# A change to a kernel

A Trainium2 kernel in Tile for eight cores. Each change is traced through the code before it is run; then its result is given, and at the end why.

## The inputs

From the reference program:

~~~python
D_MODEL = 1024
BATCH = 1
SEQ = 256
DEPTH = 1
CHUNK = 64
N_META = 16
META_PAD = CHUNK - N_META
DN_HEADS = 4
DN_DK = 128
DN_DV = 128
DN_QK = DN_HEADS * DN_DK
DN_VW = DN_HEADS * DN_DV
SHORT_CONV = 4
CONV_CH = 512
CONV_WIDTH = 31
IN_SIZES = (DN_QK, DN_QK, DN_VW, DN_HEADS, DN_HEADS, DN_VW, 2 * CONV_CH)
IN_COLS = int(sum(IN_SIZES))
IN_SPLITS = [int(i) for i in np.cumsum(IN_SIZES)[:-1]]
N_EXPERTS = 32
TOP_K = 4
D_FF = 1024
SWIGLU_LIMIT = 7.0
SWIGLU_ALPHA = 1.702
MOE_BLOCK = 256
EPS = 1e-6
kernel_name = "hybrid_deltanet_conformer_moe_block"
_drawn_inputs = setup_float32
def setup_float32(seed: int = 0) -> dict:
    key = jax.random.key(0)
    ks = jax.random.split(key, 32)
    f32 = jnp.float32
    nrm = lambda k, shape, scale: jax.random.normal(k, shape, f32) * scale
    gain = lambda k, shape: 1.0 + 0.02 * jax.random.normal(k, shape, f32)
    L = DEPTH
    dt0 = jnp.exp(jax.random.uniform(ks[5], (L, DN_HEADS), f32, np.log(1e-3), np.log(1e-1)))
    return {
        'x': nrm(ks[0], (BATCH, SEQ, D_MODEL), 1.0),
        'meta_tokens': nrm(ks[1], (N_META, D_MODEL), 1.0),
        'norm_mix_g': gain(ks[2], (L, D_MODEL)),
        'w_in': nrm(ks[3], (L, D_MODEL, IN_COLS), D_MODEL ** -0.5),
        'conv_qkv_w': nrm(ks[4], (L, SHORT_CONV, 2 * DN_QK + DN_VW), SHORT_CONV ** -0.5),
        'a_log': jnp.log(jax.random.uniform(ks[6], (L, DN_HEADS), f32, 1.0, 16.0)),
        'dt_bias': dt0 + jnp.log(-jnp.expm1(-dt0)),
        'dn_norm_g': gain(ks[7], (L, DN_DV)),
        'w_dn_out': nrm(ks[8], (L, DN_VW, D_MODEL), DN_VW ** -0.5),
        'b_glu': nrm(ks[9], (L, 2 * CONV_CH), 0.02),
        'conv_dw_w': nrm(ks[10], (L, CONV_WIDTH, CONV_CH), CONV_WIDTH ** -0.5),
        'conv_dw_b': nrm(ks[11], (L, CONV_CH), 0.02),
        'conv_ln_g': gain(ks[12], (L, CONV_CH)),
        'conv_ln_b': nrm(ks[13], (L, CONV_CH), 0.02),
        'w_conv_out': nrm(ks[14], (L, CONV_CH, D_MODEL), CONV_CH ** -0.5),
        'b_conv_out': nrm(ks[15], (L, D_MODEL), 0.02),
        'w_merge': nrm(ks[16], (L, D_MODEL, 2 * D_MODEL), D_MODEL ** -0.5),
        'b_merge': nrm(ks[17], (L, 2 * D_MODEL), 0.02),
        'w_out': nrm(ks[18], (L, D_MODEL, D_MODEL), D_MODEL ** -0.5),
        'norm_ffn_g': gain(ks[19], (L, D_MODEL)),
        'w_router': nrm(ks[20], (L, D_MODEL, N_EXPERTS), D_MODEL ** -0.5),
        'b_router': nrm(ks[21], (L, N_EXPERTS), 0.01),
        'w_gate_up': nrm(ks[22], (L, N_EXPERTS, D_MODEL, 2 * D_FF), D_MODEL ** -0.5),
        'b_gate_up': nrm(ks[23], (L, N_EXPERTS, 2 * D_FF), 0.02),
        'w_down': nrm(ks[24], (L, N_EXPERTS, D_FF, D_MODEL), D_FF ** -0.5),
        'b_down': nrm(ks[25], (L, N_EXPERTS, D_MODEL), 0.02),
        'final_norm_g': gain(ks[26], (D_MODEL,)),
    }
def setup_float32(seed=0):
    import zlib
    import numpy as np
    out = dict(_drawn_inputs(seed))
    spreads = {}
    factors = {'dn_norm_g': 4.301,
     'b_glu': 3.033,
     'conv_ln_g': 2.762,
     'conv_ln_b': 3.141,
     'b_merge': 5.569,
     'b_router': 2.792,
     'b_gate_up': 5.457,
     'b_down': 6.285,
     'final_norm_g': 7.873,
     'b_conv_out': 6.085}
    for name, (base, spread) in spreads.items():
        noise = np.random.default_rng([zlib.crc32(name.encode()), seed]).standard_normal(out[name].shape)
        drawn = base * np.exp(spread * noise) if base else spread * noise
        out[name] = __import__('jax').numpy.asarray(drawn.astype(out[name].dtype))
    for name, factor in factors.items():
        out[name] = (out[name] * factor).astype(out[name].dtype)
    return out
def setup_inputs():
    return {k: jnp.asarray(v).astype(jnp.bfloat16) for k, v in setup_float32(0).items()}
~~~

## The kernel

This version passes the check below. Parts that the changes do not touch are left out, as marked.

~~~python
from concourse import mybir
import concourse.bass as bass
BF = mybir.dt.bfloat16
F16 = mybir.dt.float16
F32 = mybir.dt.float32
U32 = mybir.dt.uint32
A = mybir.ActivationFunctionType
OP = mybir.AluOpType
EX = ("core_a", "core_b", "hbm")
HEAD = ("core_a", "core_b")
GROUPS = [list(range(8))]
NSYNC = mybir.DependencyInfo(mybir.DependencyClass.NoSync, mybir.DependencyReason.DATA)
SYNC = mybir.DependencyInfo(mybir.DependencyClass.Sync, mybir.DependencyReason.DATA)
DEPTH_DMA = 4
CAP = 64
def input_shard_spec():
    return {
        "w_gate_up": (None, EX, None, None),
        "b_gate_up": (None, EX, None),
        "w_down": (None, EX, None, None),
        "b_down": (None, EX, None),
        "w_dn_out": (None, None, EX),
# ... lines 23 to 32 left out
def kernel(tc, ins, outs):
    nc = tc.nc
    V, S, T, PL = nc.vector, nc.scalar, nc.tensor, nc.gpsimd
    PSUM = bass.MemoryType.PSUM
# ... lines 37 to 43 left out
    pp = st.enter_context(tc.tile_pool(name="pp", bufs=1))
    we = st.enter_context(tc.tile_pool(name="we", bufs=1))
    evp = st.enter_context(tc.tile_pool(name="evp", bufs=2))
    ps = st.enter_context(tc.tile_pool(name="ps", bufs=1, space=PSUM))
    cnt = [0]
    def psum(tag="ps", dt=F32, w=None):
        cnt[0] += 1
        w = w or (512 if dt == F32 else 1024)
        return ps.tile([128, w], dt, name=f"ps{cnt[0]}", tag=tag, bufs=4 if tag == "ps" else 2)
    def mk(pool, shape, dt, name, **k):
        return pool.tile(shape, dt, name=name, **k)
    tbl = S.preload_act_table_set("natural_log_exp_and_others")
    p2acts = []
    def act2(*a, **k):
        i = S.activation(*a, **k)
        tc.add_manual_dep(i.ins, tbl.ins.name, NSYNC, reason="table order")
        p2acts.append(i)
        return i
    pm = tc.tile_pool(name="pm", bufs=1)
    pmx = pm.__enter__()
    p1 = tc.tile_pool(name="p1", bufs=1)
    p1x = p1.__enter__()
    p0 = tc.tile_pool(name="p0", bufs=1)
# ... lines 67 to 75 left out
    wm_src = ins["w_merge"][0].rearrange("(k p) f -> p k f", p=128)
    def wslice(name, src, off, n, tile=None, lo=0):
        t = tile if tile is not None else mk(p1x, [128, 8, n], BF, name)
        ld(t[:, :, lo:lo + n], src[:, :, bass.ds(off, n)])
        return t
# ... lines 81 to 126 left out
    ld(xo[16:32], ins["x"][0, bass.ds(pid * 16 + 128, 16), :])
    bgu = mk(pp, [128, 2048], BF, "bgu")
    bdn = mk(pp, [128, 1024], BF, "bdn")
    wdn = mk(pmx, [128, 4, 128], BF, "wdn")
    wcv = mk(pmx, [128, 8, 128], BF, "wcv")
    wout = mk(pmx, [128, 1024], BF, "wout")
    wr = mk(pp, [128, 8, 32], BF, "wr")
    def late_loads():
        ld(wdn[:], ins["w_dn_out"][0].rearrange("(h p) f -> p h f", p=128))
        ld(wcv[64:128], ins["w_conv_out"][0].rearrange("(r p) f -> p r f", p=64))
        ld(wout[:], ins["w_out"][0])
        ld(wr[:], ins["w_router"][0].rearrange("(k p) e -> p k e", p=128))
        for e in range(4):
            ld(bgu[32 * e:32 * e + 1], ins["b_gate_up"][0, e:e + 1, :])
            ld(bdn[32 * e:32 * e + 1], ins["b_down"][0, e:e + 1, :])
    gusrc = [ins["w_gate_up"][0, e].rearrange("(k p) f -> p k f", p=128) for e in range(4)]
    dnsrc = [ins["w_down"][0, e].rearrange("(k p) f -> p k f", p=128) for e in range(4)]
    stream = []
    WG, WD = {}, {}
    def wload(tile_ap, src):
        d = nc.sync.dma_start(tile_ap, src)
        if len(stream) >= DEPTH_DMA:
            tc.add_manual_dep(d.ins, stream[-DEPTH_DMA].ins.name, SYNC, reason="pace")
        stream.append(d)
    def load_gu(e, pool, slot):
        WG[e] = []
        for k in range(8):
            t = pool.tile([128, 2048], BF, name=f"wg{e}_{k}", tag=f"wg{slot}_{k}")
            for h in range(2):
                wload(t[:, 1024 * h:1024 * h + 1024], gusrc[e][:, k, 1024 * h:1024 * h + 1024])
            WG[e].append(t)
    def load_dn(e, pool, slot):
        kt = []
        for k in range(4):
            t = pool.tile([128, 2, 1024], BF, name=f"wd{e}_{k}", tag=f"wd{slot}_{k}")
            if e < 3:
                for h in range(2):
                    wload(t[:, h], dnsrc[e][:, 2 * k + h])
            kt.append(t)
        if e == 3:
            for h in range(2):
                for k in range(4):
                    wload(kt[k][:, :, 512 * h:512 * h + 512], dnsrc[e][:, 2 * k:2 * k + 2, 512 * h:512 * h + 512])
        WD[e] = lambda k, h: kt[k // 2][:, k % 2, 512 * h:512 * h + 512]
    load_gu(0, we, 0)
    load_dn(0, we, 0)
    late_loads()
    load_gu(1, we, 1)
    identf = mk(pp, [128, 128], F32, "identf")
    PL.memset(identf[:], 0.0)
    PL.affine_select(out=identf[:], in_=identf[:], compare_op=OP.not_equal, fill=1.0, base=0,
                     pattern=[[-1, 128]], channel_multiplier=1)
    ident = mk(pp, [128, 128], BF, "ident")
    V.tensor_copy(ident[:], identf[:])
    identh = mk(pp, [128, 128], F16, "identh")
    V.tensor_copy(identh[:], identf[:])
    onesb = mk(pp, [128, 128], BF, "onesb")
    V.memset(onesb[:], 1.0)
    onesf = mk(pp, [128, 128], F32, "onesf")
    V.memset(onesf[:], 1.0)
# ... lines 187 to 191 left out
    V.memset(cst[:, 2:3], 1.0)
    def col(r, lo=0, hi=128):
        return vec[lo:hi, r:r + 1]
    warm = psum("fil")
    for i in range(70):
        T.matmul(warm[:, 0:128], lhsT=onesb[:], rhs=onesb[:], start=True, stop=True)
    ss = mk(pp, [128, 4], F32, "ss")
    V.memset(ss[:], 1.0)
# ... lines 200 to 206 left out
    rs = mk(pp, [128, 4], F32, "rs")
    def rsqrt_cols(dst, src, pool_exp, scale, eps):
        V.tensor_scalar(dst, src, scale, eps, op0=OP.mult, op1=OP.add)
        PL.tensor_tensor(dst, dst, pool_exp, op=OP.pow)
# ... lines 211 to 226 left out
    for k in range(8):
# ... lines 228 to 233 left out
        else:
            V.tensor_scalar(hnT[:, k, 16:272], p[:, 0:256], col(R_G1 + k), None, op0=OP.mult)
    def mask(name, pool, pattern_sign, strict, dt=F16):
        m = mk(pool, [128, 128], dt, name)
        PL.memset(m[:], 1.0)
        PL.affine_select(out=m[:], in_=m[:], compare_op=OP.is_gt if strict else OP.is_ge, fill=0.0, base=0,
                         pattern=[[pattern_sign, 128]], channel_multiplier=-pattern_sign)
        return m
# ... lines 242 to 247 left out
    def blockmask(name, s, off):
        m = mk(pmx, [128, 128], F16, name)
        n = 128 // s
        if off == 0:
# ... lines 252 to 254 left out
            PL.affine_select(out=v, in_=v, compare_op=OP.is_ge, fill=0.0, base=s - 1,
                             pattern=[[s, n], [0, s]], channel_multiplier=-1)
        else:
            v = m[:].rearrange("p (b w c) -> p b w c", w=2, c=s)
            n2 = n // 2
            PL.memset(m[:], 0.0)
            PL.affine_select(out=v[:, :, 0], in_=nonesh[:].rearrange("p (b w c) -> p b w c", w=2, c=s)[:, :, 0],
                             compare_op=OP.is_ge, fill=0.0, base=-s, pattern=[[-2 * s, n2], [0, s]],
                             channel_multiplier=1)
            PL.affine_select(out=v[:, :, 0], in_=v[:, :, 0], compare_op=OP.is_ge, fill=0.0, base=2 * s - 1,
                             pattern=[[2 * s, n2], [0, s]], channel_multiplier=-1)
        return m
    bd16 = blockmask("bd16", 16, 0)
    mUb = mk(pmx, [128, 128], F16, "mUb")
# ... lines 269 to 281 left out
    def wide(name, m):
        w_ = mk(pmx, [128, 272], F16, name)
        PL.tensor_copy(w_[:, 0:16], m[:, 112:128])
        PL.tensor_copy(w_[:, 16:272].rearrange("p (c f) -> p c f", c=2), m[:].unsqueeze(1).to_broadcast([128, 2, 128]))
        return w_
    wLs, wUb, wbd = wide("wLs", mLs), wide("wUb", mUb), wide("wbd", bd16)
    wid = wide("wid", identh)
    id2 = mk(pmx, [128, 64], BF, "id2")
    for h in range(2):
        PL.tensor_copy(id2[64 * h:64 * h + 64], ident[64 * h:64 * h + 64, 64 * h:64 * h + 64])
    dw = mk(pmx, [128, 16, 64], BF, "dw")
    iota = mk(pp, [128, 128], F32, "iota")
    PL.iota(iota[:], [[1, 128]], base=-1000, channel_multiplier=0, allow_small_or_imprecise_dtypes=True)
    p0.__exit__(None, None, None)
    p2 = tc.tile_pool(name="p2", bufs=1, reuse_waits="tile")
    p2x = p2.__enter__()
    msched = tc.manual_schedule(engines={mybir.EngineType.PE, mybir.EngineType.DVE, mybir.EngineType.Activation})
    msched.__enter__()
    def proj_part(p, w, k0, k1, ntok):
        for k in range(k0, k1):
            T.matmul(p[:, 0:ntok], lhsT=w(k), rhs=hnT[:, k, 272 - ntok:272], start=(k == 0), stop=(k == 7))
    def proj(w, ntok=272, tag="acc"):
        p = psum(tag)
        proj_part(p, w, 0, 8, ntok)
        return p
    def sigmoid(dst, x):
        act2(dst, x, A.Exp, scale=-1.0)
        act2(dst, dst, A.Ln, bias=1.0)
        act2(dst, dst, A.Exp, scale=-1.0)
    def cols(w, lo=0):
        return lambda k: w[:, k, lo:lo + 128]
    CS = (slice(112, 128), slice(128, 256), slice(256, 384))
    LS = (slice(0, 128), slice(128, 256), slice(256, 384))
    W = slice(112, 384)
    C3, C2 = (0, 1, 2), (1, 2)
    def conv4_pre(n, r):
        xin = mk(p1x, [128, 275], F16, f"xin{n}")
        V.memset(xin[:, 0:3], 0.0)
        d = mk(p1x, [128, 4, 128], BF, f"d{n}")
        for j in range(4):
            V.tensor_scalar(d[:, j], ident[:], col(r + j), None, op0=OP.mult)
        return xin, d
    def conv4_mm(xin, d, tag):
        c = psum(tag)
        for j in range(4):
            T.matmul(c[:, 0:272], lhsT=d[:, j], rhs=xin[:, j:j + 272], start=(j == 0), stop=(j == 3))
        return c
    def v3(t):
        return t[:].rearrange("p (c f) -> p c f", c=3)
    def bc3(m, n=3):
        return m[:].unsqueeze(1).to_broadcast([128, n, 128])
    def mm3(lhs, rhs, chunks=C3, tag="ps"):
        p = psum(tag)
        for c in chunks:
            T.matmul(p[:, CS[c]], lhsT=lhs[:, LS[c]], rhs=rhs[:, CS[c]], start=True, stop=True)
        return p
    def accum(first, second, c):
        p = psum()
        for i in c:
            for n_, (l, r_) in enumerate((first, second)):
                T.matmul(p[:, CS[i]], lhsT=l[:] if l is identh else l[:, LS[i]],
                         rhs=r_[:] if r_ is identh else r_[:, CS[i]], start=(n_ == 0), stop=(n_ == 1))
        return p
    def f16(name, tag):
        return mk(p2x, [128, 384], F16, name, tag=tag)
    B = {}
    def gen():
# ... lines 349 to 385 left out
        cps = psum("fil")
        def taps(lo, hi):
            for j in range(lo, hi):
                T.matmul(cps[64:128, 0:256], lhsT=dw[:, j], rhs=uin[:, 16 + 2 * j:272 + 2 * j],
                         start=(j == 0), stop=(j == 15))
# ... lines 391 to 423 left out
        with tc.collective(replica_groups=GROUPS, shared_outs=[every0[:]], sems=1, stream="c0") as cc:
            inc = cc.remote_dma_broadcast_einops(every0[:], mine0[:], remote_sem=cc.sems[0],
                                                 repeat="R p f -> S p R f")
            cc.wait_inc(cc.sems[0], inc, acquire=[every0[:]])
        S.copy(xinq[:, 3:275], pq[:, 0:272])
        vs = mk(p1x, [128, 272], F16, "vs")
# ... lines 430 to 483 left out
        QKT = mk(p2x, [128, 384], F16, "QKT")
# ... lines 485 to 526 left out
        every2 = evp.tile([128, 8, 256], F16, name="every2", tag="ev")
        B["every2"] = every2
        with tc.collective(replica_groups=GROUPS, shared_outs=[every2[64:128]], sems=1, stream="c2") as cc:
            inc = cc.remote_dma_broadcast_einops(every2[64:128], mine2[64:128], remote_sem=cc.sems[0],
                                                 repeat="R p f -> S p R f")
            cc.wait_inc(cc.sems[0], inc, acquire=[every2[64:128]])
        xTo = mk(pp, [128, 8, 32], BF, "xTo")
        B["xTo"] = xTo
# ... lines 535 to 539 left out
    def tok_mm(src, chunks):
        p = psum("fil", dt=F16)
        for c in chunks:
            cs = slice(128 * c, 128 * c + 128)
            T.transpose(p[:, cs], src[:, cs], identh[:])
        return p
    def tok_copy(p, n, name):
        t = mk(p2x, [128, 384], F16, name)
        S.copy(t[:, 0:128 * n], p[:, 0:128 * n])
        return t
    def warm(n, tag="fil"):
        w_ = psum(tag)
        for _ in range(n):
            T.matmul(w_[:, 0:128], lhsT=onesb[:], rhs=onesb[:], start=True, stop=True)
    pieces = gen()
    def fill(n=1):
        for _ in range(n):
            next(pieces, None)
# ... lines 558 to 637 left out
    X = pads["Xa"]
    V.tensor_tensor(X[:, W], wid[:], D[:, W], op=OP.subtract)
    N = []
# ... lines 641 to 669 left out
    Y = f16("Y3", "Ya")
    S.copy(Y[:, 128:384], pY[:, 128:384])
    X = X3
    fill(1)
    for i in range(3):
# ... lines 675 to 681 left out
        if i < 2:
# ... lines 683 to 685 left out
            Y = Yn
        X = Xn
        fill(1)
    def Xc(c):
        t = X3 if c == 0 else X
        return t[:, 128 * c:128 * c + 128]
# ... lines 692 to 753 left out
    with tc.collective(replica_groups=GROUPS, shared_outs=[every1[:]], sems=1, stream="c1") as cc:
        inc = cc.remote_dma_broadcast_einops(every1[:], mine1[:], remote_sem=cc.sems[0], repeat="R p f -> S p R f")
        cc.wait_inc(cc.sems[0], inc, acquire=[every1[:]])
    for _ in pieces:
        pass
# ... lines 759 to 786 left out
    every3 = evp.tile([128, 8, 256], F16, name="every3", tag="ev")
    with tc.collective(replica_groups=GROUPS, shared_outs=[every3[:]], sems=1, stream="c3") as cc:
        inc = cc.remote_dma_broadcast_einops(every3[:], mine3[:].rearrange("p s b c -> p s (b c)"),
                                             remote_sem=cc.sems[0], rearrange="R p S f -> S p R f")
        cc.wait_inc(cc.sems[0], inc, acquire=[every3[:]])
    p2.__exit__(None, None, None)
    p1.__exit__(None, None, None)
    pm.__exit__(None, None, None)
    pc = st.enter_context(tc.tile_pool(name="pc", bufs=1, reuse_waits="tile"))
# ... lines 796 to 815 left out
    for k in range(8):
        T.matmul(prt[0:32, 0:1], lhsT=hsq[:, 32 * k:32 * k + 32], rhs=onesb[:, 0:1], start=(k == 0), stop=(k == 7))
    rs2 = mk(pp, [32, 1], F32, "rs2")
    rsqrt_cols(rs2[:], prt[0:32, 0:1], neghalf[0:32, 0:1], 1.0 / 1024, 1e-6)
    plg = psum()
    for k in range(8):
        T.matmul(plg[0:32, 0:32], lhsT=hg[:, k], rhs=wrf[:, k], start=(k == 0), stop=(k == 7))
    pht = psum(dt=BF)
    for k in range(8):
        T.transpose(pht[0:32, 128 * k:128 * k + 128], hgb[:, k], ident[:])
    mine4 = mk(pc, [32, 1056], BF, "mine4", tag="mine4")
    lg = mk(pp, [32, 32], F32, "lg")
    V.scalar_tensor_tensor(lg[:], plg[0:32, 0:32], rs2[:], brt[:], op0=OP.mult, op1=OP.add)
    m8 = mk(pp, [32, 8], F32, "m8")
    V.max(m8[:], lg[:])
# ... lines 831 to 837 left out
    V.tensor_tensor(rest[:], rest[:], lg[:], op=OP.not_equal)
    S.activation(mine4[:, 0:512], pht[0:32, 0:512], A.Copy, scale=rs2[:])
    V.tensor_scalar(mine4[:, 512:1024], pht[0:32, 512:1024], rs2[:], None, op0=OP.mult)
    es = mk(pp, [32, 1], F32, "es")
    V.scalar_tensor_tensor(e32[:], e32[:], 1.0, rest[:], op0=OP.mult, op1=OP.mult, accum_out=es[:])
    V.reciprocal(es[:], es[:])
    V.tensor_scalar(mine4[:, 1024:1056], e32[:], es[:], None, op0=OP.mult)
    every4 = mk(pc, [128, 2, 1056], BF, "every4", tag="every4")
    with tc.collective(replica_groups=GROUPS, shared_outs=[every4[:]], sems=1, stream="c4") as cc:
        inc = cc.remote_dma_broadcast_einops(every4[:], mine4[:], remote_sem=cc.sems[0],
                                             repeat="R (t p) f -> S (R p) t f", sizes={"t": 2})
        cc.wait_inc(cc.sems[0], inc, acquire=[every4[:]])
    tbl3 = S.preload_act_table_set("silu_and_others")
    for a in p2acts:
        tc.add_manual_dep(tbl3.ins, a.ins.name, NSYNC, reason="table order")
    warm(50)
    gate = mk(pp, [128, 2, 4], F32, "gate")
    V.tensor_copy(gate[:], every4[:, :, bass.ds(pid * 4 + 1024, 4)])
    msk = mk(pp, [128, 2, 4], BF, "msk")
    V.tensor_scalar(msk[:], gate[:], 0.0, None, op0=OP.is_gt)
    ppos = psum("acc")
    T.matmul(ppos[:, 0:4], lhsT=tri[:], rhs=msk[:, 0], start=True, stop=True)
    T.matmul(ppos[:, 4:8], lhsT=tri[:], rhs=msk[:, 1], start=True, stop=False)
    T.matmul(ppos[:, 4:8], lhsT=onesb[:], rhs=msk[:, 0], start=False, stop=True)
    for t in range(2):
        T.matmul(ppos[:, 8:12], lhsT=onesb[:], rhs=msk[:, t], start=(t == 0), stop=(t == 1))
    warm(24, "ps")
    pm_ = mk(pp, [128, 2, 4], F32, "pm_")
    V.scalar_tensor_tensor(pm_[:].rearrange("p t e -> p (t e)"), msk[:].rearrange("p t e -> p (t e)"), -1000.0,
                           ppos[:, 0:8], op0=OP.mult, op1=OP.add)
    sel = mk(pc, [128, 2, 3, 64], BF, "sel")
    for t in range(2):
        V.tensor_tensor(sel[:, t], iota[:, 0:64].unsqueeze(1).to_broadcast([128, 3, 64]),
                        pm_[:, t, 0:3].unsqueeze(2).to_broadcast([128, 3, 64]), op=OP.is_equal)
    cnt_i = mk(pp, [128, 4], U32, "cnt_i")
    V.tensor_copy(cnt_i[:], ppos[:, 8:12])
    cv = [nc.values_load(cnt_i[0:1, e:e + 1], min_val=0, max_val=256) for e in range(4)]
    sel3 = mk(pc, [128, 2, 128], BF, "sel3")
    sg3 = mk(pc, [128, 2, 128], BF, "sg3")
    selg = mk(pc, [128, 2, 3, 2, 64], BF, "selg")
    for t in range(2):
        V.tensor_scalar(sel3[:, t], iota[:], pm_[:, t, 3:4], None, op0=OP.is_equal)
        for d in range(2):
            PL.tensor_tensor(selg[:, t, :, d], sel[:, t], gate[:, t, 0:3].unsqueeze(2).to_broadcast([128, 3, 64]),
                             op=OP.mult)
        PL.tensor_scalar(sg3[:, t], sel3[:, t], gate[:, t, 3:4], 0.0, op0=OP.mult, op1=OP.add)
    wk2 = st.enter_context(tc.tile_pool(name="wk2", bufs=2))
    po5 = []
    ATL = (mybir.EngineType.PE, mybir.EngineType.Activation, mybir.EngineType.DVE, mybir.EngineType.Pool,
           mybir.EngineType.SP)
    class Job:
        def __init__(self, e, xT, gT):
            self.e, self.xT, self.gT = e, xT, gT
    def gather(b, lo, n, dst, src, tag, eng):
        p = psum(tag)
        m = 4 if n == 128 else 2 if n > 64 else 8
        for i in range(m):
            for t in range(2):
                T.matmul(p[:, n * i:n * i + n], lhsT=every4[:, t, (m * b + i) * 128:(m * b + i + 1) * 128],
                         rhs=src(t), start=(t == 0), stop=(t == 1))
        eng(dst[:, m * b:m * b + m, lo:lo + n], p[:, 0:m * n].rearrange("p (b c) -> p b c", b=m))
    def gate_up(j):
        e = j.e
        j.pg = (psum(), psum())
        for q, p in enumerate(j.pg):
            for h in range(2):
                T.matmul(p[64 * h:64 * h + 64, :], lhsT=onesb[32 * e:32 * e + 1, 0:64],
                         rhs=bgu[32 * e:32 * e + 1, 1024 * q + 512 * h:1024 * q + 512 * h + 512],
                         start=True, stop=False, tile_position=(32 * e, 64 * h))
        for k in range(8):
            for q, p in enumerate(j.pg):
                for h in range(2):
                    T.matmul(p[64 * h:64 * h + 64, :], lhsT=j.xT(k),
                             rhs=WG[e][k][:, 1024 * q + 512 * h:1024 * q + 512 * h + 512],
                             start=False, stop=(k == 7))
    def swiglu(pg, pu_, dst):
        g1 = wk2.tile([128, 512], BF, name="g1", bufs=1)
        V.tensor_scalar(g1[:], pg[:], 7.0, None, op0=OP.min)
        S.activation(dst, g1[:], A.Silu, scale=1.702)
        uc_ = wk2.tile([128, 512], BF, name="uc_", bufs=1)
        V.tensor_scalar(uc_[:], pu_[:], -7.0, 7.0, op0=OP.max, op1=OP.min)
        V.scalar_tensor_tensor(dst, uc_[:], 1.0, dst, op0=OP.add, op1=OP.mult)
    def act_(j):
        j.ac = wk2.tile([128, 512], BF, name="sl", tag="sl")
        swiglu(j.pg[0], j.pg[1], j.ac[:])
    def trans(j):
        pt = psum(dt=BF)
        for b in range(4):
            T.transpose(pt[:, 128 * b:128 * b + 128], j.ac[:, 128 * b:128 * b + 128], ident[:])
        j.aT = wk2.tile([128, 512], BF, name="aT", tag="aT")
        S.activation(j.aT[:], pt[:, 0:512], A.Copy, scale=1.0 / 1.702)
    def down(j):
        e = j.e
        py = psum()
        for h in range(2):
            T.matmul(py[64 * h:64 * h + 64, :], lhsT=onesb[32 * e:32 * e + 1, 0:64],
                     rhs=bdn[32 * e:32 * e + 1, 512 * h:512 * h + 512], start=True, stop=False,
                     tile_position=(32 * e, 64 * h))
        for kk in range(8):
            lo = (kk % 4) * 128 + (kk // 4) * 64
            for h in range(2):
                T.matmul(py[64 * h:64 * h + 64, :], lhsT=j.aT[:, lo:lo + 64], rhs=WD[e](kk, h),
                         start=False, stop=(kk == 7))
        j.yE = wk2.tile([128, 512], BF, name="yE", tag="yE")
        S.copy(j.yE[:], py[:])
    def combine(j, first=False):
        for i in range(4):
            for h in range(2):
                b = i + 4 * h
                T.matmul(po5[b // 2][:, 256 * (b % 2):256 * (b % 2) + 256],
                         lhsT=j.yE[64 * h:64 * h + 64, 128 * i:128 * i + 128], rhs=j.gT(h),
                         start=(first and b % 2 == 0), stop=False, skip_group_check=True)
    def gate_t(dst, src, tag, n=2):
        p = psum(tag, dt=BF)
        for t in range(2):
            T.transpose(p[:, 128 * t:128 * t + 128], src(t), ident[:])
        S.copy(dst.rearrange("p (s t q) -> p t s q", t=2, s=8),
               p[:, 0:256].rearrange("p (t s q) -> p t s q", t=2, s=8))
    sox = mk(pc, [128, 2, 64], BF, "sox")
    sgx = mk(pc, [128, 2, 2, 64], BF, "sgx")
    gx = mk(pc, [128, 256], BF, "gx")
    xx = mk(pc, [128, 8, 64], BF, "xx")
    base = mk(pc, [128, 1], F32, "base")
    def more(e, first):
        with tc.If(cv[e] > first):
            V.memset(base[:], float(first))
            with tc.For_i(first, cv[e], 64):
                for t in range(2):
                    V.tensor_scalar(sox[:, t], iota[:, 0:64], base[:], pm_[:, t, e:e + 1], op0=OP.add, op1=OP.is_equal)
                    V.tensor_scalar(sgx[:, t], sox[:, t].unsqueeze(1).to_broadcast([128, 2, 64]),
                                    gate[:, t, e:e + 1], None, op0=OP.mult)
                gather(0, 0, 64, xx, lambda t: sox[:, t], "ps", V.tensor_copy)
                gate_t(gx[:], lambda t: sgx[:, t].rearrange("p a s -> p (a s)"), "ps")
                j = Job(e, lambda k: xx[:, k], lambda h: gx[64 * h:64 * h + 64])
                gate_up(j)
                act_(j)
                trans(j)
                down(j)
                combine(j)
                V.tensor_scalar(base[:], base[:], 64.0, None, op0=OP.add)
    xe = mk(pc, [128, 8, 192], BF, "xe")
    GT = mk(pc, [128, 3, 256], BF, "GT")
    J = [Job(e, lambda k, e=e: xe[:, k, 64 * e:64 * e + 64], lambda h, e=e: GT[64 * h:64 * h + 64, e])
         for e in range(3)]
    for b in range(4):
        gather(b, 0, 192, xe, lambda t: sel[:, t].rearrange("p e s -> p (e s)"), ("acc", "ps")[b % 2],
               V.tensor_copy if b % 2 else S.copy)
    gate_up(J[0])
    act_(J[0])
    for e in range(3):
        gate_t(GT[:, e], lambda t: selg[:, t, e].rearrange("p a s -> p (a s)"), "acc" if e % 2 else "fil")
    x3 = mk(pc, [128, 8, 128], BF, "x3")
    for b in range(2):
        gather(b, 0, 128, x3, lambda t: sel3[:, t], ("acc", "fil")[b], (S.copy, V.tensor_copy)[b])
    GT3 = mk(pc, [128, 256], BF, "GT3")
    gate_t(GT3[:], lambda t: sg3[:, t], "fil")
    trans(J[0])
    gate_up(J[1])
    act_(J[1])
    down(J[0])
    po5.extend([psum("acc"), psum("acc"), psum("fil"), psum("fil")])
    trans(J[1])
    combine(J[0], True)
    more(0, 64)
    load_gu(3, we, 0)
    load_dn(3, we, 0)
    gate_up(J[2])
    act_(J[2])
    down(J[1])
    trans(J[2])
    combine(J[1])
    more(1, 64)
    down(J[2])
    combine(J[2])
    more(2, 64)
    more(3, 128)
    pg3 = [psum() for _ in range(4)]
    for f in range(4):
        T.matmul(pg3[f][:], lhsT=onesb[96:97, :], rhs=bgu[96:97, 512 * f:512 * f + 512], start=True, stop=False,
                 tile_position=(96, 0))
    for k in range(8):
        for f in range(4):
            T.matmul(pg3[f][:], lhsT=x3[:, k], rhs=WG[3][k][:, 512 * f:512 * f + 512], start=False, stop=(k == 7))
    aT3 = []
    for f in range(2):
        a3 = wk2.tile([128, 512], BF, name="a3", tag="sl")
        swiglu(pg3[f], pg3[2 + f], a3[:])
        pt = psum(dt=BF)
        for b in range(4):
            T.transpose(pt[:, 128 * b:128 * b + 128], a3[:, 128 * b:128 * b + 128], ident[:])
        t3 = wk2.tile([128, 512], BF, name="t3", tag="aT")
        S.activation(t3[:], pt[:, 0:512], A.Copy, scale=1.0 / 1.702)
        aT3 += [t3[:, 128 * b:128 * b + 128] for b in range(4)]
    every5 = []
    for h in range(2):
        py = psum()
        T.matmul(py[:], lhsT=onesb[96:97, :], rhs=bdn[96:97, 512 * h:512 * h + 512], start=True, stop=False,
                 tile_position=(96, 0))
        for k in range(8):
            T.matmul(py[:], lhsT=aT3[k], rhs=WD[3](k, h), start=False, stop=(k == 7))
        y3 = wk2.tile([128, 512], BF, name="y3", tag="yE")
        for i in range(2):
            (S.copy, V.tensor_copy)[i](y3[:, 256 * i:256 * i + 256], py[:, 256 * i:256 * i + 256])
        mine5 = mk(pc, [128, 8, 4, 32], BF, f"mine5{h}")
        for i in range(2):
            for b in range(4 * h + 2 * i, 4 * h + 2 * i + 2):
                T.matmul(po5[b // 2][:, 256 * (b % 2):256 * (b % 2) + 256], lhsT=y3[:, 128 * (b - 4 * h):128 * (b - 4 * h) + 128],
                         rhs=GT3[:], start=False, stop=True, skip_group_check=True)
            (S.copy, V.tensor_copy)[i](mine5[:, :, 2 * i:2 * i + 2].rearrange("p s b c -> p b s c"),
                                       po5[2 * h + i][:].rearrange("p (b s c) -> p b s c", b=2, s=8))
        ev5 = evp.tile([128, 8, 128], BF, name=f"every5{h}", tag="ev")
        every5.append(ev5)
        with tc.collective(replica_groups=GROUPS, shared_outs=[ev5[:]], sems=1, stream=f"c5{h}") as cc:
            inc = cc.remote_dma_broadcast_einops(ev5[:], mine5[:].rearrange("p s b c -> p s (b c)"),
                                                 remote_sem=cc.sems[0], rearrange="R p S f -> S p R f")
            cc.wait_inc(cc.sems[0], inc, acquire=[ev5[:]])
    warm(40, "ps")
    pf = psum()
    for h in range(2):
        for r in range(8):
            T.matmul(pf[:, 128 * h:128 * h + 128], lhsT=ident[:], rhs=every5[h][:, r], start=(r == 0), stop=(r == 7))
    oT = mk(pp, [128, 8, 32], F32, "oT")
    V.tensor_tensor(oT[:], pf[:, 0:256].rearrange("p (k c) -> p k c", k=8), hT[:], op=OP.add)
    fsq = mk(pp, [128, 256], BF, "fsq")
    S.activation(fsq[:], oT[:].rearrange("p k c -> p (k c)"), A.Square)
    og = mk(pp, [128, 8, 32], BF, "og")
    V.tensor_tensor(og[:], oT[:], vec[:, R_GF:R_GF + 8].unsqueeze(2).to_broadcast([128, 8, 32]), op=OP.mult)
    pfs = psum()
    for k in range(8):
        T.matmul(pfs[0:32, 0:1], lhsT=fsq[:, 32 * k:32 * k + 32], rhs=onesb[:, 0:1], start=(k == 0), stop=(k == 7))
    rs6 = mk(pp, [32, 1], F32, "rs6")
    rsqrt_cols(rs6[:], pfs[0:32, 0:1], neghalf[0:32, 0:1], 1.0 / 1024, 1e-6)
    pft = psum(dt=BF)
    for k in range(8):
        T.transpose(pft[0:32, 128 * k:128 * k + 128], og[:, k], ident[:])
    mine6 = [mk(pc, [32, 512], BF, f"mine6{h}") for h in range(2)]
    S.activation(mine6[0][:], pft[0:32, 0:512], A.Copy, scale=rs6[:])
    V.tensor_scalar(mine6[1][:], pft[0:32, 512:1024], rs6[:], None, op0=OP.mult)
    msched.__exit__(None, None, None)
    osrc = outs[0][0].rearrange("(t p) d -> p t d", p=128)
    for h in range(2):
        every6 = mk(pc, [128, 2, 512], BF, f"every6{h}", tag=f"every6{h}")
        with tc.collective(replica_groups=GROUPS, shared_outs=[every6[:]], sems=1, stream=f"c6{h}") as cc:
            inc = cc.remote_dma_broadcast_einops(every6[:], mine6[h][:], remote_sem=cc.sems[0],
                                                 repeat="R (t p) f -> S (R p) t f", sizes={"t": 2})
            cc.wait_inc(cc.sems[0], inc, acquire=[every6[:]])
        (nc.sync, nc.scalar)[h].dma_start(osrc[:, :, 512 * h:512 * h + 512], every6[:])
    st.close()
~~~

## The check

Each version is built for the chip and then run in the instruction-level simulator with its race detector on. The run must end, and the outputs must be finite and agree with the reference within bounds. A version can fail by a data race, a semaphore race, a deadlock, NaN or inf, wrong values, a read of memory that it has not written, or a refusal by the build. The simulator fills memory that was never written with NaN and refuses most reads of bytes that still belong to an earlier tile. Tile gives a tile its slot at its first write; tiles of one tag take their slots in the order in which the code first writes them, while other ready work may be reordered; a deadlock over slots is found when the kernel is built.

## Change 1, to the kernel above

~~~diff
--- before.py
+++ after.py
@@ -159,14 +159,9 @@
         kt = []
         for k in range(4):
             t = pool.tile([128, 2, 1024], BF, name=f"wd{e}_{k}", tag=f"wd{slot}_{k}")
-            if e < 3:
-                for h in range(2):
-                    wload(t[:, h], dnsrc[e][:, 2 * k + h])
+            for h in range(2):
+                wload(t[:, h], dnsrc[e][:, 2 * k + h])
             kt.append(t)
-        if e == 3:
-            for h in range(2):
-                for k in range(4):
-                    wload(kt[k][:, :, 512 * h:512 * h + 512], dnsrc[e][:, 2 * k:2 * k + 2, 512 * h:512 * h + 512])
         WD[e] = lambda k, h: kt[k // 2][:, k % 2, 512 * h:512 * h + 512]
     load_gu(0, we, 0)
     load_dn(0, we, 0)
@@ -290,8 +285,8 @@
     for h in range(2):
         PL.tensor_copy(id2[64 * h:64 * h + 64], ident[64 * h:64 * h + 64, 64 * h:64 * h + 64])
     dw = mk(pmx, [128, 16, 64], BF, "dw")
-    iota = mk(pp, [128, 128], F32, "iota")
-    PL.iota(iota[:], [[1, 128]], base=-1000, channel_multiplier=0, allow_small_or_imprecise_dtypes=True)
+    iota = mk(pp, [128, 64], F32, "iota")
+    PL.iota(iota[:], [[1, 64]], base=-1000, channel_multiplier=0, allow_small_or_imprecise_dtypes=True)
     p0.__exit__(None, None, None)
     p2 = tc.tile_pool(name="p2", bufs=1, reuse_waits="tile")
     p2x = p2.__enter__()
@@ -850,6 +845,8 @@
     tbl3 = S.preload_act_table_set("silu_and_others")
     for a in p2acts:
         tc.add_manual_dep(tbl3.ins, a.ins.name, NSYNC, reason="table order")
+    xx = mk(pc, [128, 8, 64], BF, "xx")
+    PL.memset(xx[:], 0.0)
     warm(50)
     gate = mk(pp, [128, 2, 4], F32, "gate")
     V.tensor_copy(gate[:], every4[:, :, bass.ds(pid * 4 + 1024, 4)])
@@ -865,26 +862,23 @@
     pm_ = mk(pp, [128, 2, 4], F32, "pm_")
     V.scalar_tensor_tensor(pm_[:].rearrange("p t e -> p (t e)"), msk[:].rearrange("p t e -> p (t e)"), -1000.0,
                            ppos[:, 0:8], op0=OP.mult, op1=OP.add)
-    sel = mk(pc, [128, 2, 3, 64], BF, "sel")
+    sel = mk(pc, [128, 2, 4, 64], BF, "sel")
     for t in range(2):
-        V.tensor_tensor(sel[:, t], iota[:, 0:64].unsqueeze(1).to_broadcast([128, 3, 64]),
-                        pm_[:, t, 0:3].unsqueeze(2).to_broadcast([128, 3, 64]), op=OP.is_equal)
+        V.tensor_tensor(sel[:, t], iota[:].unsqueeze(1).to_broadcast([128, 4, 64]),
+                        pm_[:, t].unsqueeze(2).to_broadcast([128, 4, 64]), op=OP.is_equal)
     cnt_i = mk(pp, [128, 4], U32, "cnt_i")
     V.tensor_copy(cnt_i[:], ppos[:, 8:12])
     cv = [nc.values_load(cnt_i[0:1, e:e + 1], min_val=0, max_val=256) for e in range(4)]
-    sel3 = mk(pc, [128, 2, 128], BF, "sel3")
-    sg3 = mk(pc, [128, 2, 128], BF, "sg3")
-    selg = mk(pc, [128, 2, 3, 2, 64], BF, "selg")
-    for t in range(2):
-        V.tensor_scalar(sel3[:, t], iota[:], pm_[:, t, 3:4], None, op0=OP.is_equal)
-        for d in range(2):
-            PL.tensor_tensor(selg[:, t, :, d], sel[:, t], gate[:, t, 0:3].unsqueeze(2).to_broadcast([128, 3, 64]),
-                             op=OP.mult)
-        PL.tensor_scalar(sg3[:, t], sel3[:, t], gate[:, t, 3:4], 0.0, op0=OP.mult, op1=OP.add)
+    po5 = [psum("acc"), psum("acc"), psum("fil"), psum("fil")]
+    for p in po5:
+        T.matmul(p[:], lhsT=onesb[:], rhs=xx[:].rearrange("p a b -> p (a b)"), start=True, stop=False,
+                 skip_group_check=True)
+    selg = mk(pc, [128, 2, 4, 2, 64], BF, "selg")
+    for d in range(2):
+        PL.tensor_tensor(selg[:, :, :, d].rearrange("p t e s -> p (t e) s"),
+                         sel[:].rearrange("p t e s -> p (t e) s"),
+                         gate[:].rearrange("p t e -> p (t e)").unsqueeze(2).to_broadcast([128, 8, 64]), op=OP.mult)
     wk2 = st.enter_context(tc.tile_pool(name="wk2", bufs=2))
-    po5 = []
-    ATL = (mybir.EngineType.PE, mybir.EngineType.Activation, mybir.EngineType.DVE, mybir.EngineType.Pool,
-           mybir.EngineType.SP)
     class Job:
         def __init__(self, e, xT, gT):
             self.e, self.xT, self.gT = e, xT, gT
@@ -940,13 +934,13 @@
                          start=False, stop=(kk == 7))
         j.yE = wk2.tile([128, 512], BF, name="yE", tag="yE")
         S.copy(j.yE[:], py[:])
-    def combine(j, first=False):
+    def combine(j):
         for i in range(4):
             for h in range(2):
                 b = i + 4 * h
                 T.matmul(po5[b // 2][:, 256 * (b % 2):256 * (b % 2) + 256],
                          lhsT=j.yE[64 * h:64 * h + 64, 128 * i:128 * i + 128], rhs=j.gT(h),
-                         start=(first and b % 2 == 0), stop=False, skip_group_check=True)
+                         start=False, stop=False, skip_group_check=True)
     def gate_t(dst, src, tag, n=2):
         p = psum(tag, dt=BF)
         for t in range(2):
@@ -956,106 +950,107 @@
     sox = mk(pc, [128, 2, 64], BF, "sox")
     sgx = mk(pc, [128, 2, 2, 64], BF, "sgx")
     gx = mk(pc, [128, 256], BF, "gx")
-    xx = mk(pc, [128, 8, 64], BF, "xx")
     base = mk(pc, [128, 1], F32, "base")
-    def more(e, first):
-        with tc.If(cv[e] > first):
-            V.memset(base[:], float(first))
-            with tc.For_i(first, cv[e], 64):
-                for t in range(2):
-                    V.tensor_scalar(sox[:, t], iota[:, 0:64], base[:], pm_[:, t, e:e + 1], op0=OP.add, op1=OP.is_equal)
-                    V.tensor_scalar(sgx[:, t], sox[:, t].unsqueeze(1).to_broadcast([128, 2, 64]),
-                                    gate[:, t, e:e + 1], None, op0=OP.mult)
-                gather(0, 0, 64, xx, lambda t: sox[:, t], "ps", V.tensor_copy)
-                gate_t(gx[:], lambda t: sgx[:, t].rearrange("p a s -> p (a s)"), "ps")
-                j = Job(e, lambda k: xx[:, k], lambda h: gx[64 * h:64 * h + 64])
-                gate_up(j)
-                act_(j)
-                trans(j)
-                down(j)
-                combine(j)
+    def more_in(e, first):
+        for t in range(2):
+            V.tensor_scalar(sox[:, t], iota[:], first, pm_[:, t, e:e + 1], op0=OP.add, op1=OP.is_equal)
+        gather(0, 0, 64, xx, lambda t: sox[:, t], "ps", V.tensor_copy)
+        for t in range(2):
+            V.tensor_scalar(sgx[:, t], sox[:, t].unsqueeze(1).to_broadcast([128, 2, 64]), gate[:, t, e:e + 1], None,
+                            op0=OP.mult)
+        gate_t(gx[:], lambda t: sgx[:, t].rearrange("p a s -> p (a s)"), "ps")
+        j = Job(e, lambda k: xx[:, k], lambda h: gx[64 * h:64 * h + 64])
+        gate_up(j)
+        act_(j)
+        return j
+    def more_out(j):
+        trans(j)
+        down(j)
+        combine(j)
+        with tc.If(cv[j.e] > 128):
+            V.memset(base[:], 128.0)
+            with tc.For_i(128, cv[j.e], 64):
+                i = more_in(j.e, base[:])
+                trans(i)
+                down(i)
+                combine(i)
                 V.tensor_scalar(base[:], base[:], 64.0, None, op0=OP.add)
-    xe = mk(pc, [128, 8, 192], BF, "xe")
-    GT = mk(pc, [128, 3, 256], BF, "GT")
+    def more(e):
+        with tc.If(cv[e] > 64):
+            more_out(more_in(e, 64.0))
+    xe = mk(pc, [128, 8, 256], BF, "xe")
+    GT = mk(pc, [128, 4, 256], BF, "GT")
     J = [Job(e, lambda k, e=e: xe[:, k, 64 * e:64 * e + 64], lambda h, e=e: GT[64 * h:64 * h + 64, e])
-         for e in range(3)]
+         for e in range(4)]
     for b in range(4):
-        gather(b, 0, 192, xe, lambda t: sel[:, t].rearrange("p e s -> p (e s)"), ("acc", "ps")[b % 2],
+        gather(b, 0, 256, xe, lambda t: sel[:, t].rearrange("p e s -> p (e s)"), "ps",
                V.tensor_copy if b % 2 else S.copy)
+    more(0)
     gate_up(J[0])
     act_(J[0])
-    for e in range(3):
-        gate_t(GT[:, e], lambda t: selg[:, t, e].rearrange("p a s -> p (a s)"), "acc" if e % 2 else "fil")
-    x3 = mk(pc, [128, 8, 128], BF, "x3")
-    for b in range(2):
-        gather(b, 0, 128, x3, lambda t: sel3[:, t], ("acc", "fil")[b], (S.copy, V.tensor_copy)[b])
-    GT3 = mk(pc, [128, 256], BF, "GT3")
-    gate_t(GT3[:], lambda t: sg3[:, t], "fil")
+    for e in range(4):
+        gate_t(GT[:, e], lambda t: selg[:, t, e].rearrange("p a s -> p (a s)"), "ps")
     trans(J[0])
+    more(1)
     gate_up(J[1])
     act_(J[1])
+    load_gu(3, we, 0)
     down(J[0])
-    po5.extend([psum("acc"), psum("acc"), psum("fil"), psum("fil")])
+    load_dn(3, we, 0)
     trans(J[1])
-    combine(J[0], True)
-    more(0, 64)
-    load_gu(3, we, 0)
-    load_dn(3, we, 0)
+    combine(J[0])
+    more(2)
     gate_up(J[2])
     act_(J[2])
     down(J[1])
     trans(J[2])
     combine(J[1])
-    more(1, 64)
+    with tc.If(cv[3] > 64):
+        j3 = more_in(3, 64.0)
+    gate_up(J[3])
+    act_(J[3])
     down(J[2])
+    trans(J[3])
     combine(J[2])
-    more(2, 64)
-    more(3, 128)
-    pg3 = [psum() for _ in range(4)]
-    for f in range(4):
-        T.matmul(pg3[f][:], lhsT=onesb[96:97, :], rhs=bgu[96:97, 512 * f:512 * f + 512], start=True, stop=False,
-                 tile_position=(96, 0))
-    for k in range(8):
-        for f in range(4):
-            T.matmul(pg3[f][:], lhsT=x3[:, k], rhs=WG[3][k][:, 512 * f:512 * f + 512], start=False, stop=(k == 7))
-    aT3 = []
-    for f in range(2):
-        a3 = wk2.tile([128, 512], BF, name="a3", tag="sl")
-        swiglu(pg3[f], pg3[2 + f], a3[:])
-        pt = psum(dt=BF)
-        for b in range(4):
-            T.transpose(pt[:, 128 * b:128 * b + 128], a3[:, 128 * b:128 * b + 128], ident[:])
-        t3 = wk2.tile([128, 512], BF, name="t3", tag="aT")
-        S.activation(t3[:], pt[:, 0:512], A.Copy, scale=1.0 / 1.702)
-        aT3 += [t3[:, 128 * b:128 * b + 128] for b in range(4)]
+    with tc.If(cv[3] > 64):
+        more_out(j3)
     every5 = []
+    py = psum()
     for h in range(2):
-        py = psum()
-        T.matmul(py[:], lhsT=onesb[96:97, :], rhs=bdn[96:97, 512 * h:512 * h + 512], start=True, stop=False,
-                 tile_position=(96, 0))
-        for k in range(8):
-            T.matmul(py[:], lhsT=aT3[k], rhs=WD[3](k, h), start=False, stop=(k == 7))
-        y3 = wk2.tile([128, 512], BF, name="y3", tag="yE")
-        for i in range(2):
-            (S.copy, V.tensor_copy)[i](y3[:, 256 * i:256 * i + 256], py[:, 256 * i:256 * i + 256])
-        mine5 = mk(pc, [128, 8, 4, 32], BF, f"mine5{h}")
-        for i in range(2):
-            for b in range(4 * h + 2 * i, 4 * h + 2 * i + 2):
-                T.matmul(po5[b // 2][:, 256 * (b % 2):256 * (b % 2) + 256], lhsT=y3[:, 128 * (b - 4 * h):128 * (b - 4 * h) + 128],
-                         rhs=GT3[:], start=False, stop=True, skip_group_check=True)
-            (S.copy, V.tensor_copy)[i](mine5[:, :, 2 * i:2 * i + 2].rearrange("p s b c -> p b s c"),
-                                       po5[2 * h + i][:].rearrange("p (b s c) -> p b s c", b=2, s=8))
-        ev5 = evp.tile([128, 8, 128], BF, name=f"every5{h}", tag="ev")
+        T.matmul(py[64 * h:64 * h + 64, :], lhsT=onesb[96:97, 0:64], rhs=bdn[96:97, 512 * h:512 * h + 512],
+                 start=True, stop=False, tile_position=(96, 64 * h))
+    j = J[3]
+    for kk in range(8):
+        lo = (kk % 4) * 128 + (kk // 4) * 64
+        for h in range(2):
+            T.matmul(py[64 * h:64 * h + 64, :], lhsT=j.aT[:, lo:lo + 64], rhs=WD[3](kk, h), start=False,
+                     stop=(kk == 7))
+    y3 = wk2.tile([128, 512], BF, name="y3", tag="yE")
+    for i in range(2):
+        (S.copy, V.tensor_copy)[i](y3[:, 256 * i:256 * i + 256], py[:, 256 * i:256 * i + 256])
+    mine5 = [mk(pc, [128, 8, 4, 32], BF, f"mine5{i}") for i in range(2)]
+    for i in range(2):
+        for h in range(2):
+            b0 = 4 * h + 2 * i
+            for b in (b0, b0 + 1):
+                T.matmul(po5[b // 2][:, 256 * (b % 2):256 * (b % 2) + 256],
+                         lhsT=y3[64 * h:64 * h + 64, 128 * (b % 4):128 * (b % 4) + 128], rhs=j.gT(h),
+                         start=False, stop=True, skip_group_check=True)
+            (S.copy, V.tensor_copy)[h](mine5[i][:, :, 2 * h:2 * h + 2].rearrange("p s b c -> p b s c"),
+                                       po5[b0 // 2][:].rearrange("p (b s c) -> p b s c", b=2, s=8))
+        ev5 = evp.tile([128, 8, 128], BF, name=f"every5{i}", tag="ev")
         every5.append(ev5)
-        with tc.collective(replica_groups=GROUPS, shared_outs=[ev5[:]], sems=1, stream=f"c5{h}") as cc:
-            inc = cc.remote_dma_broadcast_einops(ev5[:], mine5[:].rearrange("p s b c -> p s (b c)"),
+        with tc.collective(replica_groups=GROUPS, shared_outs=[ev5[:]], sems=1, stream=f"c5{i}") as cc:
+            inc = cc.remote_dma_broadcast_einops(ev5[:], mine5[i][:].rearrange("p s b c -> p s (b c)"),
                                                  remote_sem=cc.sems[0], rearrange="R p S f -> S p R f")
             cc.wait_inc(cc.sems[0], inc, acquire=[ev5[:]])
     warm(40, "ps")
     pf = psum()
-    for h in range(2):
+    pf4 = pf[:, 0:256].rearrange("p (h i c) -> p i h c", h=2, i=2)
+    for i in range(2):
         for r in range(8):
-            T.matmul(pf[:, 128 * h:128 * h + 128], lhsT=ident[:], rhs=every5[h][:, r], start=(r == 0), stop=(r == 7))
+            T.matmul(pf4[:, i], lhsT=ident[:], rhs=every5[i][:, r].rearrange("p (h c) -> p h c", h=2),
+                     start=(r == 0), stop=(r == 7))
     oT = mk(pp, [128, 8, 32], F32, "oT")
     V.tensor_tensor(oT[:], pf[:, 0:256].rearrange("p (k c) -> p k c", k=8), hT[:], op=OP.add)
     fsq = mk(pp, [128, 256], BF, "fsq")
~~~

### Trace

1. Hunks in order.
 - `load_dn`: expert 3 now loads like the others, by row block.
 - `iota`: 128 columns become 64.
 - `xx`: allocated earlier and zeroed by GpSimd.
 - `sel`: four experts wide; `sel3`, `sg3` and `ATL` go.
 - `po5`: taken early (two "acc", two "fil" banks) and zeroed by matmuls on `xx`.
 - `selg`: four experts, built on GpSimd with merged dims.
 - `combine`: always `start=False`.
 - `more`: split into `more_in` and `more_out`, with a nested If and loop from 128.
 - `xe`, `GT`: four experts; gathers and `gate_t` move to "ps".
 - Calls reordered; `load_gu(3)` and `load_dn(3)` move; J[3] replaces the `pg3` path.
 - Tail: one `py`, `mine5` indexed by i, `pf4` strided.

2. `load_dn(3)`: for k=0..3 and h=0,1, `t[:, h]` gets row block 2k+h. `WD[3](kk,h)` reads `kt[kk//2][:, kk%2, 512h:...]`. kk=0 reads kt[0] half 0, kk=5 reads kt[2] half 1, kk=7 reads kt[3] half 1. All eight halves are loaded, and the count of eight paced DMAs stays.

3. Does moving the expert-3 loads overwrite weights still in use? They share tags `wg0_k` and `wd0_k` with expert 0. Readers of WG[0] are `more(0)` (its loop included) and `gate_up(J[0])`, both before `load_gu(3)`. Readers of WD[0] are `more(0)` and `down(J[0])`, and `load_dn(3)` is written after `down(J[0])`. The slot is free by then, and nothing later names WG[0] or WD[0]; no wait runs backwards.

4. `iota` at 64 columns: the printed readers are `sel` (`iota[:]` to [128,4,64]) and `sox` ([128,64]). Values are -1000..-937. `pm_` is position minus 1000 for a selected token. `more_in` adds 64.0, or `base` starting at 128, then compares, so it covers positions 64..127, then 128..191 and on. Small integers are exact in fp32. One immediate and one [P,1] pointer are each a legal scalar kind for VectorE. Whether a left-out line reads `iota` cannot be seen.

5. `po5` start. `PL.memset(xx[:], 0.0)` precedes `rhs=xx[:]`, [128,512] bf16 against `onesb` [128,128]: 512 fp32 columns over 128 partitions, a whole bank. With `start=True` it overwrites with 0 and sets every bit. The Trainium skill's PSUM page says a matmul without the first flag adds where the bit is set, so every later `start=False` combine adds onto 0. No later `start=True` lands in these four banks, which keeps the bits. The later overwrite of `xx` by `gather` is an ordered write after read.

6. Slots of "acc" and "fil", two each. `ppos` holds one "acc" until `pm_` and `cnt_i` have read it; both reads are written before the `po5` matmuls. The `warm(50)` "fil" tile has no reader. After `po5`, does any call ask for "acc" or "fil"? `gather` and `gate_t` now pass "ps", the remaining `warm` call passes "ps", and `py` and `pf` use the default "ps". No request would wait on `po5`.

7. `sel` and `selg`. `selg[:, :, :, d]` has strides t 512, e 128, so (t e) merges as 8 steps of 128; `sel` merges as 8 of 64; `gate` as 8. All are in SBUF, so the bar on GpSimd in PSUM does not apply. `gather` with n=256 gives m=2: two 256-column groups in one bank, b=0..3 filling `xe[:, 2b:2b+2, 0:256]`, to 8 blocks. The second group's start clears bits only after the first group is finished. `gate_t` reads `selg[:, t, e]` as [128,128], two copies, so `GT[64h:64h+64, e]` holds the slots in either half.

8. "ps" has four banks. `gate_up` takes two, freed by `act_`; `trans` one; `down` one. At `down(J[0])` then `trans(J[1])` the tiles of J[1] have been read earlier in VectorE order. At most four are ever wanted, and each has its reader written before the next need.

9. wk2 tags with two slots. "aT": at `more(1)`, J[0].aT is live until `down(J[0])`. The first extra job's aT takes the other slot and is read by its `down`; the nested loop's aT then needs a slot. The scheduler takes slots from a free pool, so the one just released serves; a strict rotation would instead choose J[0]'s slot and lock up. The free pool closes this, though it is the tightest place. `more(2)` beside J[1].aT and the nested loop beside J[3].aT repeat the pattern.

10. "sl" across the split If: J[2].ac is read by `trans(J[2])`, then j3.ac is written in the first If, and J[3].ac takes the other slot. `trans(J[3])` frees it, and `trans(j3)` precedes the nested job's tile. j3.ac is written under `cv[3] > 64` and read under the same condition, so a taken read always has its write. `gx` likewise: filled in the first If, read by `combine(j3)`, overwritten only by the nested `more_in` afterwards. How the builder counts semaphores across the two blocks is not printed. The same kind of dependence, `xx` and `sox` reused between separate Ifs, was already in the code.

11. "yE": every tile is combined before the second following `down`. `y3` comes after `combine(J[2])` and `more_out(j3)`. Nothing is held too long.

12. Row tiles. PSUM collisions arise between different row tiles in one bank, by the PSUM page. `combine` with h=0 uses b=0..3, banks po5[0..1]; h=1 uses b=4..7, banks po5[2..3]. In the tail, po5[b0//2] is po5[2h+i], so h=0 stays in 0,1 and h=1 in 2,3. The row halves never share a bank.

13. Tail. `py` rows 64h hold columns 512h onward; `y3[64h.., 128*(b%4)]` is block b=4h+b%4, correct for i=1, h=1: b=6,7, columns 256..511. `mine5[i][:, :, 2h:2h+2]` holds blocks 4h+2i and the next. In `pf4`, column h·128+i·64+c is block 4h+2i+c//32, matching `oT`'s k. The i=1 start clears bits of the finished i=0 sums only; data stays. Each `po5` bank is copied after both its last matmuls. `every5` keeps two "ev" slots.

14. Capacity: expert 3 had 128 direct slots and now has 64 plus `more_in(3, 64.0)`, plus the loop from 128; every token still lands once. Space shrinks on balance: `x3`, `GT3`, `sel3` and `sg3` go, `xe` adds 1 KiB.

15. Weighing: no certain fault was found. The riskiest new access is the nested job's aT slot beside a live J tile, closed by free-pool slot choice, with the j3 tile crossing two Ifs next. The forecast is a pass, with a build deadlock as the main alternative.

Verdict before the run: it passes the check (chance of passing: 76 in 100).

### Result

The version deadlocked.

~~~text
concourse.bass_interp.DeadlockException: Deadlock detected!
Tile aT_1910 (needed by I-1833, BassTileConditionalBlock from kernel.py::979) is waiting for a slot of tag 'aT' (without tag= or offset=, a tile's tag is its name) of pool 'wk2' (bufs=2); only 1 of that tag's slots is held (by aT_1831), but this control-flow block can't start until as many are free as its body uses.
Tile wd3_0_2153 (needed by I-2154, InstDMACopy from kernel.py::147) is waiting for a slot of tag 'wd0_0' of pool 'we' (bufs=1); all of that tag's slots are held by wd0_0_205.
Tile wd3_1_2156 (needed by I-2157, InstDMACopy from kernel.py::147) is waiting for a slot of tag 'wd0_1' of pool 'we' (bufs=1); all of that tag's slots are held by wd0_1_208.
If the tiles on a line above must be live at the same time, raise bufs= for their tag or give some of them another tag.
Core 0, ins I-2065, InstMatmult from kernel.py::898 deadlocked waiting for instruction I-1833, BassTileConditionalBlock from kernel.py::979 to start in instruction I-2065
Core 0, ins I-2065, InstMatmult from kernel.py::898 deadlocked waiting for instruction I-2034, InstMatmult from kernel.py::927 to start in instruction I-2065
Core 0, ins I-2065, InstMatmult from kernel.py::898 deadlocked waiting for instruction I-1913, InstMatmult from kernel.py::927 to start in instruction I-2065
Core 0, ins I-2066, InstMatmult from kernel.py::898 deadlocked waiting for instruction I-2065, InstMatmult from kernel.py::898 to start in instruction I-2066
Core 0, ins I-2067, InstMatmult from kernel.py::898 deadlocked waiting for instruction I-2065, InstMatmult from kernel.py::898 to start in instruction I-2067
Core 0, ins I-2068, InstMatmult from kernel.py::898 deadlocked waiting for instruction I-2065, InstMatmult from /op
~~~

## Why change 1 failed

Another version passed the same check. Against the failing version:

~~~diff
--- before.py
+++ after.py
@@ -911,16 +911,16 @@
         uc_ = wk2.tile([128, 512], BF, name="uc_", bufs=1)
         V.tensor_scalar(uc_[:], pu_[:], -7.0, 7.0, op0=OP.max, op1=OP.min)
         V.scalar_tensor_tensor(dst, uc_[:], 1.0, dst, op0=OP.add, op1=OP.mult)
-    def act_(j):
-        j.ac = wk2.tile([128, 512], BF, name="sl", tag="sl")
+    def act_(j, ac=None):
+        j.ac = ac or wk2.tile([128, 512], BF, name="sl", tag="sl")
         swiglu(j.pg[0], j.pg[1], j.ac[:])
-    def trans(j):
+    def trans(j, aT=None):
         pt = psum(dt=BF)
         for b in range(4):
             T.transpose(pt[:, 128 * b:128 * b + 128], j.ac[:, 128 * b:128 * b + 128], ident[:])
-        j.aT = wk2.tile([128, 512], BF, name="aT", tag="aT")
+        j.aT = aT or wk2.tile([128, 512], BF, name="aT", tag="aT")
         S.activation(j.aT[:], pt[:, 0:512], A.Copy, scale=1.0 / 1.702)
-    def down(j):
+    def down(j, yE=None):
         e = j.e
         py = psum()
         for h in range(2):
@@ -932,7 +932,7 @@
             for h in range(2):
                 T.matmul(py[64 * h:64 * h + 64, :], lhsT=j.aT[:, lo:lo + 64], rhs=WD[e](kk, h),
                          start=False, stop=(kk == 7))
-        j.yE = wk2.tile([128, 512], BF, name="yE", tag="yE")
+        j.yE = yE or wk2.tile([128, 512], BF, name="yE", tag="yE")
         S.copy(j.yE[:], py[:])
     def combine(j):
         for i in range(4):
@@ -951,6 +951,8 @@
     sgx = mk(pc, [128, 2, 2, 64], BF, "sgx")
     gx = mk(pc, [128, 256], BF, "gx")
     base = mk(pc, [128, 1], F32, "base")
+    acx = mk(pc, [128, 512], BF, "acx")
+    aTx = mk(pc, [128, 512], BF, "aTx")
     def more_in(e, first):
         for t in range(2):
             V.tensor_scalar(sox[:, t], iota[:], first, pm_[:, t, e:e + 1], op0=OP.add, op1=OP.is_equal)
@@ -961,18 +963,18 @@
         gate_t(gx[:], lambda t: sgx[:, t].rearrange("p a s -> p (a s)"), "ps")
         j = Job(e, lambda k: xx[:, k], lambda h: gx[64 * h:64 * h + 64])
         gate_up(j)
-        act_(j)
+        act_(j, acx)
         return j
     def more_out(j):
-        trans(j)
-        down(j)
+        trans(j, aTx)
+        down(j, acx)
         combine(j)
         with tc.If(cv[j.e] > 128):
             V.memset(base[:], 128.0)
             with tc.For_i(128, cv[j.e], 64):
                 i = more_in(j.e, base[:])
-                trans(i)
-                down(i)
+                trans(i, aTx)
+                down(i, acx)
                 combine(i)
                 V.tensor_scalar(base[:], base[:], 64.0, None, op0=OP.add)
     def more(e):
~~~

The fault is `more(1)` written between `trans(J[0])` and `down(J[0])`. The line named for I-1833 counts to `with tc.If(cv[e] > 64):` in `more`.

The deciding rule is in the message: a control-flow block cannot start until as many slots are free as its body uses. That body traces two "aT" tiles, one from `trans(j)` in `more_out` and one from `trans(i)` in the nested `tc.For_i`. The tag has `bufs=2`, so both must be free. One, aT_1831, is held by `J[0].aT`, whose last reader is `down(J[0])`. Under `manual_schedule` the PE order puts `more(1)` and `gate_up(J[1])` ahead of `down(J[0])`, so the block waits for a reader queued behind it. The "wd0" lines follow from this: `load_dn(3)` waits for slots that `down(J[0])` would free.

In the passing kernel `more(0, 64)` also ran beside a live `J[1].aT`, but its body made one aT tile, and one slot was free.

The repair gives the extra jobs a fixed `aTx` through `trans(j, aTx)` and `trans(i, aTx)`, so the block asks for no "aT" slot. That is a cure. `acx` likewise takes the "sl" and "yE" tiles out of the blocks.

On a chip. The build stops while the instructions are being ordered, so no program exists and nothing reaches a chip.

The trace in hindsight. Step 9 went wrong. It found the right place and the right live tile, then closed with "The scheduler takes slots from a free pool, so the one just released serves". That looked only at how slots inside a block are handed out as the body proceeds. The block cannot start until as many slots are free as its body uses, so reuse inside the body did not bring its need for "aT" below two. Step 15 repeats the false closure with "closed by free-pool slot choice".

The printed arithmetic was available: two `trans` calls per block, `bufs=2`, one `J[0].aT` pending. The language of the passing kernel hinted at it too, with a one-job body beside one live aT. That a block is scheduled as one unit was known.

Step 9's remark that `more(2)` and the J[3] site "repeat the pattern" was true: each has a live aT and a two-aT body, so each would meet the same shortage (not run). The repaired version has none of the three.

Step 3 holds: `load_dn(3)` waits for `down(J[0])`, which is written before it, and it is stuck only because the block ahead of that reader cannot start.

To carry over. When a loop or second job is nested inside an If, count the tiles of each tag that the whole body uses, written before the block or in it, but no more than `bufs`, add the other tiles still live before the block with readers queued behind it, and compare the sum with `bufs` to see whether the block can start. The cap is needed because the version that passed makes two `g1` tiles in one such body with `bufs=1`, so a body may reuse slots once it holds all of a tag's slots.
